# A change to a kernel

A Trainium2 kernel in raw Bass. Each change is traced through the code before it is run; then its result is given, and at the end why.

## The inputs

From the reference program:

~~~python
D_MODEL = 1024
BATCH = 1
SEQ = 512
DEPTH = 2
CHUNK = 64
Q_BLOCK = 128
MIX_WIDTH = D_MODEL
FOX_HEADS = 8
FOX_HEAD_DIM = 64
FOX_WIDTH = FOX_HEADS * FOX_HEAD_DIM
RET_HEADS = 4
RET_HEAD_DIM = 128
RET_WIDTH = RET_HEADS * RET_HEAD_DIM
IN_WIDTH = 3 * FOX_WIDTH + FOX_HEADS + 4 * RET_WIDTH
ROPE_BASE = 10000.0
N_GROUPS = 4
EXPERTS_PER_GROUP = 8
N_EXPERTS = N_GROUPS * EXPERTS_PER_GROUP
TOP_K_INNER = 2
D_EXPERT = D_MODEL // 2
DISPATCH_BLOCK = 128
RMS_EPS = 1e-6
kernel_name = 'hybrid_fox_retnet_hmoe_trunk'
_drawn_inputs = setup_inputs
def setup_inputs(seed: int = 0) -> dict:
    key = jax.random.key(seed)
    ks = jax.random.split(key, 14)
    f32 = jnp.float32
    def nrm(k, shape, scale):
        return jax.random.normal(k, shape, f32) * scale
    return {
        'x': nrm(ks[0], (BATCH, SEQ, D_MODEL), 1.0),
        'norm_mix_w': 1.0 + nrm(ks[1], (DEPTH, D_MODEL), 0.1),
        'w_in': nrm(ks[2], (DEPTH, D_MODEL, IN_WIDTH), D_MODEL ** -0.5),
        'fox_forget_b': jax.random.uniform(ks[3], (DEPTH, FOX_HEADS), f32, 1.0, 3.0),
        'w_out': nrm(ks[4], (DEPTH, MIX_WIDTH, D_MODEL), MIX_WIDTH ** -0.5),
        'norm_ffn_w': 1.0 + nrm(ks[5], (DEPTH, D_MODEL), 0.1),
        'w_router_group': nrm(ks[6], (DEPTH, D_MODEL, N_GROUPS), D_MODEL ** -0.5),
        'b_router_group': nrm(ks[7], (DEPTH, N_GROUPS), 0.01),
        'w_router_expert': nrm(ks[8], (DEPTH, D_MODEL, N_EXPERTS), D_MODEL ** -0.5),
        'b_router_expert': nrm(ks[9], (DEPTH, N_EXPERTS), 0.01),
        'w_expert_gate': nrm(ks[10], (DEPTH, N_EXPERTS, D_MODEL, D_EXPERT), D_MODEL ** -0.5),
        'w_expert_up': nrm(ks[11], (DEPTH, N_EXPERTS, D_MODEL, D_EXPERT), D_MODEL ** -0.5),
        'w_expert_down': nrm(ks[12], (DEPTH, N_EXPERTS, D_EXPERT, D_MODEL), D_EXPERT ** -0.5),
        'norm_final_w': 1.0 + nrm(ks[13], (D_MODEL,), 0.1),
    }
def setup_inputs(seed=0):
    import zlib
    import numpy as np
    out = dict(_drawn_inputs(seed))
    spreads = {}
    factors = {'b_router_group': 3.272}
    for name, (base, spread) in spreads.items():
        noise = np.random.default_rng([zlib.crc32(name.encode()), seed]).standard_normal(out[name].shape)
        drawn = base * np.exp(spread * noise) if base else spread * noise
        out[name] = __import__('jax').numpy.asarray(drawn.astype(out[name].dtype))
    for name, factor in factors.items():
        out[name] = (out[name] * factor).astype(out[name].dtype)
    return out
~~~

## The kernel

This version passes the check below. Parts that the changes do not touch are left out, as marked.

~~~python
import numpy as np
import concourse.bass as bass
from concourse import mybir
from contextlib import ExitStack
F32 = mybir.dt.float32
F32R = mybir.dt.float32r
I16 = mybir.dt.int16
I32 = mybir.dt.int32
ALU = mybir.AluOpType
ACT = mybir.ActivationFunctionType
AX = mybir.AxisListType
P = 128
DEPTH, T, D = 2, 512, 1024
NT = T // P
KC = D // P
FH, FD = 8, 64
RH, RD = 4, 128
CHUNK = 64
NG, EPG, TOPK = 4, 8, 2
NE = NG * EPG
# ... lines 21 to 24 left out
SLOTS = 64
# ... lines 26 to 29 left out
NMORE = NOV + NOV % 2
NCOL = NE + NMORE
# ... lines 32 to 34 left out
RING = 3
# ... lines 36 to 65 left out
XF0 = OH0 + 2 * T
# ... lines 67 to 71 left out
RA0, RB2 = XT0, HF0 + 2 * 512
# ... lines 73 to 84 left out
def const_layout():
    parts = [("ident", P), ("mask", P), ("ones", P), ("lower", P), ("slot", P),
             ("g", NG), ("o", EPG), ("over", MAXBLK - 1), ("step", MAXBLK - 1), ("blk", NMORE),
             ("row", TOPK * NT), ("x", NE), ("off", 1), ("eps", 1), ("one", 1), ("head", FH)]
    at, out = 0, {}
# ... lines 90 to 94 left out
def constants():
# ... lines 96 to 116 left out
    half = RD // 2
# ... lines 118 to 121 left out
    lg = np.log(1.0 - 2.0 ** (-5.0 - np.arange(RH)))
# ... lines 123 to 138 left out
def steps(layer):
# ... lines 140 to 153 left out
    first = 1 + 8 + 3
# ... lines 155 to 171 left out
    last = [("PT", FH - 2), ("PT", FH - 1)]
# ... lines 173 to 178 left out
    out += [("RV", 0), ("ws", 3)] + [("RS", 2, j) for j in range(NT)] + [("ml", 3)]
    out += [("RV", 1), ("RN", 0), ("mh", 4), ("ws", 4)] + [("RS", 3, j) for j in range(NT)] + [("ml", 4)]
# ... lines 181 to 198 stand in the diff
def banks():
    acc, uses, where = 0, [0] * 8, {}
    for s in STEPS_OF[0] + [("more",)]:
        kind = s[0]
        if kind in ("gate", "mh", "ml", "ws", "T", "rs", "fv"):
# ... lines 204 to 211 stand in the diff
            elif s[1] == 0:
                made = [(("v", "rv", t), t) for t in range(NT)]
            else:
                made = []
            for name, b in made:
# ... lines 217 to 230 left out
        elif kind == "lg":
            s, b = s[:2], (2, 3, 6, 7)[s[1]]
        elif kind == "fT":
# ... lines 234 to 241 stand in the diff
            b = 6
        elif kind == "more":
            b = 2
        elif kind in ("begin", "wp", "wo"):
            b = s[1] % 2 if s[2] else s[1]
        elif s not in where:
# ... lines 248 to 254 left out
def trunk_kernel(nc, x, norm_mix_w, w_in, fox_forget_b, w_out, norm_ffn_w, w_router_group, b_router_group,
                 w_router_expert, b_router_expert, w_expert_gate, w_expert_up, w_expert_down, norm_final_w,
                 const, rope, decay, number, out):
    with ExitStack() as ctx:
# ... lines 259 to 263 left out
        area = sb("area", [P, AREA])
# ... lines 265 to 278 left out
        slot_tok = sb("slot_tok", [P, NCOL])
        slot_w = sb("slot_w", [P, NCOL])
# ... lines 281 to 284 left out
        def k(name):
            return kst[:, CONST[name][0]:CONST[name][1]]
        def at(start, n, parts=P):
            return area[0:parts, start:start + n]
        def split(name, start, shape):
            return nc.alloc_sbuf_tensor_at(name, [P, *shape], F32R, offset=area_base + 4 * start)
# ... lines 291 to 300 left out
        rv = at(RV0, NT * 512).rearrange("p (t n) -> p t n", t=NT)
# ... lines 302 to 307 left out
        wo = [at(WO0 + i * KC * 512, KC * 512).rearrange("p (c n) -> p c n", c=KC) for i in range(2)]
# ... lines 309 to 315 left out
        xn2 = [at(start, D) for start in XN0]
        wexp = [(at(s * EXPERT, 2 * KC * DE).rearrange("p (g c n) -> p g c n", g=2, c=KC),
# ... lines 318 to 323 stand in the diff
        y_hi = [split(f"y_hi{i}", YH0 + i * 1024, [512]) for i in range(2)]
        y_lo = [split(f"y_lo{i}", YH0 + i * 1024 + 512, [512]) for i in range(2)]
        onehot = [split(f"onehot{i}", OH0 + i * T, [T]) for i in range(2)]
        negc = at(TA0, T, FH)
        free = [MX0]
        def rt(*shape):
            n = int(np.prod(shape))
            v = at(free[0], n)
            free[0] += n
            if len(shape) == 1:
                return v
            names = "abcd"[:len(shape)]
            return v.rearrange(f"p ({' '.join(names)}) -> p {' '.join(names)}",
                               **{c: s for c, s in zip(names, shape)})
        def rt_one_pass(name, *shape):
# ... lines 339 to 354 stand in the diff
        cnt = rt(NE)
        ovc, cum, ovb = rt(NE), rt(NE), rt(NE)
        cmp_ov = rt(NE, MAXBLK - 1)
        hot_w = at(free[0], TOPK * NT * NE).rearrange("p (a b) -> p a b", b=NE)
        rsel = rt(TOPK, NT, NE)
# ... lines 360 to 368 left out
        wbig = rt(512).rearrange("p (j h s) -> p j h s", j=4, h=2)
        wbig_flat = wbig.rearrange("p j h s -> p (j h s)")
        assert free[0] <= PB0
        bank = [ctx.enter_context(nc.psum_tensor(f"bank{i}", [P, 512], F32)) for i in range(8)]
        more_bank = bank[WHERE[("more",)][0]][:, 256:512]
        full = [sem(f"bank{i}_full") for i in range(8)]
        freed = [sem(f"bank{i}_free") for i in range(8)]
# ... lines 376 to 412 left out
        s_rin = sem("router_exp_asked")
# ... lines 414 to 417 left out
        s_first_hot = sem("first_expert_one_hots_ready")
# ... lines 419 to 422 left out
        s_w = [[sem(f"slot{s}_{n}_loaded") for n in ("gate", "up", "down")] for s in range(RING)]
        s_gat = [sem(f"rows_gathered{i}") for i in range(3)]
        s_xtf, s_xt = sem("block_transposed"), sem("block_input_ready")
        s_gh = sem("expert_gate_done")
        s_gu, s_sg, s_h = sem("gate_up_done"), sem("silu_done"), sem("hidden_ready")
# ... lines 428 to 443 left out
        def result(name, layer):
            b, n = WHERE[name]
            return b, layer * USES[b] + n + 1
        def is_full(eng, name, layer):
            b, n = result(name, layer)
            eng.wait_ge(full[b], n)
        def is_taken(eng, name, layer):
            b, n = result(name, layer)
            eng.wait_ge(freed[b], 2 * n)
        def may_fill(eng, name, layer):
            b, n = result(name, layer)
            if not isinstance(n, int) or n > 1:
                eng.wait_ge(freed[b], 2 * (n - 1))
# ... lines 457 to 464 stand in the diff
        @block.sync
        def _(sp):
# ... lines 467 to 502 left out
            def load_rows(layer, e, slot, i):
                weight = (w_expert_gate, w_expert_up)[i]
                sp.dma_start(wexp[slot][0][:, i, :, :].rearrange("p c n -> p (c n)"),
                             weight[layer, e, :, :].rearrange("(p c) n -> p (c n)", p=P)).then_inc(s_w[slot][i], 16)
# ... lines 507 to 509 left out
            def load_down(layer, e, slot):
                sp.dma_start(wexp[slot][1].rearrange("p (b j) n -> p b (j n)", b=2), down_rows(layer, e)
                             ).then_inc(s_w[slot][2], 16)
            for layer in range(DEPTH):
# ... lines 514 to 553 left out
                def load_expert(e, slot):
                    for i, used in enumerate((s_gh, s_gu)):
                        sp.wait_ge(used, e + (layer * NE - RING + 1))
                        load_rows(layer, e, slot, i)
                    sp.wait_ge(s_yf, e + (layer * NE - RING + 1))
# ... lines 559 to 592 left out
        def _(pool):
            for layer in range(DEPTH):
                for n in range(NU):
# ... lines 596 to 599 left out
                    elif UNITS[n] == ("ff",):
                        nc.gpsimd.tensor_tensor(w_hi[g % CUT][:, :, 32:32 + FH], slab[g % RAW][:, :, 0:FH],
                                                w_hi[g % CUT][:, :, 0:FH].bitcast(F32), ALU.subtract).then_inc(s_wlo, 1)
                    else:
                        nc.gpsimd.tensor_tensor(w_lo[g % CUT][:, :, :], slab[g % RAW],
                                                w_hi[g % CUT][:, :, :].bitcast(F32), ALU.subtract).then_inc(s_wlo, 1)
# ... lines 606 to 609 left out
                for q in range(KC):
                    half, c = q // 4, 2 * (q % 4)
                    pool.wait_ge(s_woh, layer * KC + q + 1)
                    nc.gpsimd.tensor_tensor(wo_lo[half][:, c:c + 2, :], wo[half][:, c:c + 2, :],
                                            wo_hi[half][:, c:c + 2, :].bitcast(F32), ALU.subtract).then_inc(s_wol, 1)
                for t in range(NT):
                    pool.wait_ge(s_xn2, layer * NT + t + 1)
# ... lines 617 to 623 stand in the diff
                pool.wait_ge(freed[b], 2 * n - 1)
                for t in range(NT):
                    pool.wait_ge(s_rows[t], 16 * (layer + 1))
                def gather(e):
# ... lines 628 to 643 stand in the diff
                            nc.gpsimd.tensor_copy(gcur[:, 0:1], gath[:, bass.ds(j + NE, 1)]).then_inc(o["idx"], 1)
                            pool.wait_ge(o["idx"], j + 1)
                            pool.sem_inc(s_passed, 1)
                            pool.indirect_dma_start(out=xg[0], out_offset=None, in_=rows_dram,
# ... lines 648 to 650 left out
                            pool.sem_inc(s_passed, 1)
# ... lines 652 to 660 left out
        def _(act):
            chain = [0]
            def link(ins):
                chain[0] += 1
                ins.then_inc(s_act, 1)
                act.wait_ge(s_act, chain[0])
# ... lines 667 to 680 left out
            for layer in range(DEPTH):
                def split_slab(n, layer=layer):
                    g = layer * NU + n
                    act.wait_ge(s_slab[g % RAW], 16 * (g // RAW + 1))
                    nc.scalar.activation(w_hi[g % CUT][:, :, :], slab[g % RAW], ACT.Copy).then_inc(s_whi, 1)
# ... lines 686 to 691 left out
                for s in STEPS_OF[layer]:
# ... lines 693 to 708 left out
                    elif kind == "rb":
                        b, n = result(s, layer)
                        is_full(act, s, layer)
                        nc.scalar.activation(rows_rstd, bank[b][:, :], ACT.Copy).then_inc(freed[b], 2)
                    elif kind == "ff":
                        if layer == 0:
                            for i, name in enumerate(("lower", "ones")):
                                nc.scalar.activation(sums[:, i, :], k(name), ACT.Copy).then_inc(s_sums, 1)
                            nc.scalar.activation(head[:, :], k("head"), ACT.Copy).then_inc(s_sums, 1)
# ... lines 718 to 771 left out
                    elif kind == "PT":
# ... lines 773 to 775 left out
                        nc.scalar.activation(probT[h % 2][:, tblk(j):tblk(j) + T - P * j], bank[b][:, P * j:T], ACT.Copy
                                             ).then_inc(freed[b], 2)
                    elif kind == "PV" and s[2] == NT - 1:
# ... lines 779 to 781 left out
                        nc.scalar.activation(mixed[:, m, :], bank[b][:, :], ACT.Copy).then_inc(freed[b], 2)
# ... lines 783 to 787 left out
                    elif kind == "mh":
# ... lines 789 to 793 left out
                        nc.scalar.activation(mix_hi[:, m, :], mixed[:, m, :], ACT.Copy).then_inc(s_mh, 1)
# ... lines 795 to 817 left out
                    elif kind == "wo":
# ... lines 819 to 827 left out
                        nc.scalar.activation(xn2[t].rearrange("p (h j q) -> p h j q", h=2, j=4),
                                             xres[:, t, :].rearrange("p (q h j) -> p h j q", h=2, j=4), ACT.Copy,
                                             scale=stat[:, 16 + t:17 + t]).then_inc(s_xn2, 1)
                    elif kind == "fT" and s[2] == 0:
                        b, n = result(s, layer)
# ... lines 833 to 838 stand in the diff
                                act.wait_ge(s_vm, layer * 6 + (0 if kind == "fv" else 3) + s[1] + 1)
# ... lines 840 to 848 stand in the diff
                    act.wait_ge(s_gh, layer * NE + e + 1)
                    nc.scalar.activation(sg, bank[0][:, 0:256], ACT.Silu).then_inc(s_sg, 1)
                def high_part(e):
                    act.wait_ge(s_yf, layer * NE + e + 1)
                    nc.scalar.activation(y_hi[e % 2][:, :], bank[3][:, :], ACT.Copy, scale=slot_w[:, e:e + 1]
# ... lines 854 to 863 left out
                with act.If(n_more > 0):
                    with act.Fori(0, NOV) as j:
                        with act.If(n_more > j):
                            act.wait_ge(o["gate_up"], j + 1)
                            nc.scalar.activation(sg, bank[0][:, 0:256], ACT.Silu).then_inc(o["silu"], 1)
                            act.wait_ge(o["down"], j + 1)
                            nc.scalar.activation(y_hi[0][:, :], bank[1][:, :], ACT.Copy,
                                                 scale=slot_w[:, bass.ds(j + NE, 1)]).then_inc(o["out_hi"], 1)
# ... lines 872 to 881 left out
        def _(dve):
            chain = [0]
            def link(ins):
                chain[0] += 1
                ins.then_inc(s_dve, 1)
                dve.wait_ge(s_dve, chain[0])
            tt, ts, red = nc.vector.tensor_tensor, nc.vector.tensor_scalar, nc.vector.tensor_reduce
            def over(v, n):
                return v.unsqueeze(1).broadcast_to([P, n, v.shape[1]])
            def each(v, n):
                return v.unsqueeze(len(v.shape)).broadcast_to([*v.shape, n])
# ... lines 893 to 897 left out
            def rows_of(layer, name, c0, c1):
                b, n = result(name, layer)
                is_full(dve, name, layer)
                found = (bank[b] if name == ("table",) else more_bank)[:, 0:c1 - c0]
                ts(gath[:, c0:c1], found, k("off"), None, ALU.add).then_inc(freed[b], 1)
                return ts(slot_tok[:, c0:c1], found, float(EMPTY), None, ALU.add)
            def weigh(layer):
# ... lines 905 to 909 left out
                tt(hot_w, a12f.rearrange("p k t e -> p (k t) e"), each(wk.rearrange("p k t -> p (k t)"), NE), ALU.mult
                   ).then_inc(s_wtin, 1)
            def slot_weights(layer):
                b, n = result(("wtab",), layer)
                is_full(dve, ("wtab",), layer)
# ... lines 915 to 924 stand in the diff
                link(red(own_group, gfi, AX.X, ALU.min))
                link(ts(pen, k("g"), own_group, NEG, ALU.not_equal, ALU.mult))
                link(tt(near.rearrange("p (g e) -> p g e", g=NG), e_log, each(pen, EPG), ALU.add))
                link(red(top, near, AX.X, ALU.max))
# ... lines 929 to 950 stand in the diff
                    own = slice(NT * c, NT * (c + 1))
                    tt(hot_slot[:, own, :], over(k("slot"), NT), each(p_rank[:, own], P), ALU.is_equal
                       ).then_inc(s_hots, 1)
                tt(hot_exp[:, :, :], a12f.rearrange("p k t e -> p (k t) e"), each(k("row"), NE), ALU.mult
# ... lines 955 to 957 left out
                nc.vector.tensor_copy(cnt, bank[b][:, 0:NE]).then_inc(freed[b], 2)
# ... lines 959 to 962 left out
                rows_of(layer, ("table",), 0, NE).then_inc(freed[b], 1)
# ... lines 964 to 978 left out
            def further(layer):
# ... lines 980 to 997 left out
                tt(hot_more[:, :, :], cmp_col, each(k("row"), NMORE), ALU.mult).then_inc(s_morein, 1)
# ... lines 999 to 1002 left out
            for layer in range(DEPTH):
# ... lines 1004 to 1007 left out
                for s in STEPS_OF[layer]:
                    kind = s[0]
                    if kind == "T":
# ... lines 1011 to 1014 left out
                        for i in range(4):
                            c, own = 4 * half + i, slice(P * t, P * (t + 1))
                            nc.vector.scalar_tensor_tensor(out=h_lo[:, c, own],
                                                           in0=bank[2 * (t % 2) + half][:, P * i:P * (i + 1)],
                                                           scalar=nmw[:, layer, c:c + 1], in1=h_hi[:, c, own].bitcast(F32),
                                                           op0=ALU.mult, op1=ALU.subtract).then_inc(s_hlo, 1)
                        if layer == 0 and (t, half) == (0, 1):
                            dve.wait_ge(s_whi, 1)
                            tt(w_lo[0][:, :, :], slab[0], w_hi[0][:, :, :].bitcast(F32), ALU.subtract).then_inc(s_wlo, 1)
# ... lines 1024 to 1077 left out
                    elif kind == "gate":
# ... lines 1079 to 1084 left out
                        g, buf, done = rg[:, i, :], tmp[i % 2], layer * RH + i + 1
                        stt = nc.vector.scalar_tensor_tensor
                        if s[2] == 0:
# ... lines 1088 to 1090 left out
                            stt(out=buf, in0=g, scalar=-1.0, in1=g, op0=ALU.mult, op1=ALU.min).then_inc(s_gabs, 1)
                        elif s[2] == 1:
                            dve.wait_ge(s_gln, done)
                            stt(out=buf, in0=g, scalar=0.0, in1=buf, op0=ALU.min, op1=ALU.subtract
                                ).then_inc(s_glog, 1)
                        else:
                            dve.wait_ge(s_gexp, done)
                            tt(g, g, buf, ALU.mult).then_inc(s_gate, 1)
                    elif kind == "S":
# ... lines 1100 to 1109 left out
                        for h, row in heads:
                            b, n = result(("S", h, qb), layer)
                            dve.wait_ge(s_exp, row)
                            dve.sem_inc(freed[b], 2)
# ... lines 1114 to 1116 left out
                            ts(pr, pr, share, None, ALU.mult).then_inc(s_prob, 1)
                    elif kind == "RS":
# ... lines 1119 to 1123 left out
                        tt(prob[r % 2][:, tblk(j):tblk(j) + T - P * j], bank[b][:, P * j:T], dk[:, r, 0:T - P * j],
                           ALU.mult).then_inc(freed[b], 2)
# ... lines 1126 to 1130 left out
                    elif kind == "RN":
# ... lines 1132 to 1134 left out
                        dve.sem_inc(freed[b], 2)
# ... lines 1136 to 1138 left out
                    elif kind == "RV":
# ... lines 1140 to 1146 left out
                        tt(probT[0][:, T * (r % 2):T * (r % 2 + 1)], bank[b][:, :], rg[:, r, :], ALU.mult
                           ).then_inc(freed[b], 2)
                    elif kind == "wo":
# ... lines 1150 to 1153 left out
                        tt(xs, xs, bank[b][:, :], ALU.add).then_inc(freed[b], 2)
                        if half:
                            is_taken(dve, ("wo", t, 0), layer)
                            is_taken(dve, s, layer)
                            dve.sem_inc(s_xmid, 1)
                    elif kind == "fT" and s[2]:
                        t = s[1]
                        b, n = result(s, layer)
                        is_full(dve, s, layer)
# ... lines 1163 to 1179 stand in the diff
                        is_full(dve, s, layer)
# ... lines 1181 to 1191 stand in the diff
                              bank[1][:, 0:256].rearrange("p (q j) -> p j q", j=2), ALU.mult)
                def low_part(e, weight, found=3):
                    return nc.vector.scalar_tensor_tensor(out=y_lo[e % 2][:, :], in0=bank[found][:, :], scalar=weight,
# ... lines 1195 to 1198 left out
                def hidden(e):
# ... lines 1200 to 1204 left out
                    dve.wait_ge(s_gu, g)
# ... lines 1206 to 1214 left out
                    slot_one_hot(e, slot_tok[:, e:e + 1]).then_inc(s_oh, 1)
# ... lines 1216 to 1220 left out
                def result_low(e):
                    dve.wait_ge(s_yh, layer * NE + e + 1)
                    low_part(e, slot_w[:, e:e + 1]).then_inc(s_yl, 1)
# ... lines 1224 to 1233 left out
                for e in range(NE - 1):
                    if e == 3:
# ... lines 1236 to 1238 left out
                        dve.sem_inc(freed[b], 1)
                        dve.sem_inc(s_more, 1)
# ... lines 1241 to 1247 left out
                with dve.If(n_more > 0):
                    with dve.Fori(0, NOV) as j:
                        with dve.If(n_more > j):
                            dve.wait_ge(o["xt_full"], j + 1)
                            tt(at(XT0, 512), bank[0][:, :], wbig_flat, ALU.mult).then_inc(o["xt"], 1)
# ... lines 1253 to 1259 left out
                            low_part(0, slot_w[:, bass.ds(j + NE, 1)], 1).then_inc(o["out_lo"], 1)
                            for part in range(2):
# ... lines 1262 to 1268 left out
                                dve.sem_inc(o["added_half"], 1)
                            dve.sem_inc(o["added"], 1)
# ... lines 1271 to 1276 left out
        def _(pe):
            mm, tr = nc.tensor.matmul, nc.tensor.transpose
            ident = k("ident")
# ... lines 1280 to 1291 left out
            def unread(b, *widths):
                for n in widths:
                    mm(bank[b][:, 0:n], ident, kst[:, 0:n], start=True, stop=True)
# ... lines 1295 to 1316 left out
            for layer in range(DEPTH):
                srow = layer * FH * NT
                for s in STEPS_OF[layer]:
                    kind = s[0]
                    if kind in ("gate", "mh", "ml", "ws", "rs", "table", "wtab") or kind == "fv" and s[1] < 3:
                        continue
# ... lines 1323 to 1329 stand in the diff
                        name, first = ("wo", *s[1:3]), s[3] == 0
                    else:
                        name, first = s, kind != "wo"
                    if kind not in ("S", "V", "fv", "rv", "T"):
# ... lines 1334 to 1358 left out
                    elif kind in ("fv", "rv"):
                        pe.wait_ge(s_wlo, layer * NU + UNITS.index(s) + 1)
                        for t in range(NT):
# ... lines 1362 to 1364 left out
                            if s[1] == 3:
                                last.then_inc(full[WHERE[("v", kind, t)][0]], 1)
# ... lines 1367 to 1387 left out
                    elif kind == "S":
# ... lines 1389 to 1402 left out
                        for h, _, rows in pair:
                            mm(bank[2 + h % 2][:, 0:width], head[rows, h:h + 1].broadcast_to([32 + FH, P]),
                               forget[rows, 0:width], start=False, stop=True).then_inc(full[2 + h % 2], 1)
# ... lines 1406 to 1467 left out
                    elif kind == "rank":
# ... lines 1469 to 1474 left out
                        last = mm(o[:, 0:NE], sums[:, 0, :], chosen[:, t, :], start=(t == 0), stop=True)
                    elif kind == "count":
                        for t in range(NT):
                            last = mm(o[:, 0:NE], sums[:, 1, :], chosen[:, t, :], start=(t == 0), stop=(t == NT - 1))
# ... lines 1479 to 1494 stand in the diff
                        done = True
                    if done:
# ... lines 1497 to 1503 stand in the diff
                    pe.wait_ge(s_tabin, layer + 1)
                    table(bank[b], hot_exp, NE, TOPK * layer).then_inc(full[b], 1)
                def weights_by_expert():
                    b, n = result(("wtab",), layer)
                    may_fill(pe, ("wtab",), layer)
# ... lines 1509 to 1520 stand in the diff
                        last = tr(bank[0][:, P * j:P * (j + 1)], xg[e % 3][:, P * j:P * (j + 1)], ident)
                    last.then_inc(s_xtf, 1)
# ... lines 1523 to 1528 left out
                def spread_block(e, tiles):
# ... lines 1530 to 1532 left out
                    for t in tiles:
                        for half in range(2):
                            u = spread_use(layer, e, t)
                            if u > 1:
                                pe.wait_ge(s_sa[2 * (t % 2) + half], u - 1)
# ... lines 1538 to 1549 stand in the diff
                                          start=(c == 0), stop=(c == KC - 1))
                        if before is not None and i == 0:
                            last.then_inc(s_gh, 1)
                    return last
# ... lines 1554 to 1563 left out
                    return last
                def per(i):
                    return len(range(i, NE, RING))
# ... lines 1567 to 1578 stand in the diff
                    if e == 1:
                        pe.wait_ge(s_morein, layer + 1)
                        table(more_bank, hot_more, NMORE)
                    if e == 2:
                        weight_table(more_bank[:, NMORE:2 * NMORE], hot_more_w
                                     ).then_inc(full[WHERE[("more",)][0]], 1)
                    if e:
# ... lines 1586 to 1592 stand in the diff
                    down(i).then_inc(s_yf, 1)
                    if e and e < NE - 1:
# ... lines 1595 to 1605 left out
                with pe.If(n_more > 0):
                    for i in range(4):
                        pe.wait_ge(s_sa[i], spread_use(layer, NE - 2, NT - 1))
                    with pe.Fori(0, NOV) as j:
                        with pe.If(n_more > j):
# ... lines 1611 to 1614 left out
                            pe.wait_ge(o["xt"], j + 1)
                            pe.wait_ge(o["weights"], (j + 1) * 48)
                            gate_up(0).then_inc(o["gate_up"], 1)
# ... lines 1618 to 1656 left out
~~~

## The check

Each version is built for the chip and then run in the instruction-level simulator with its race detector on. The run must end, and the outputs must be finite and agree with the reference within bounds. A version can fail by a data race, a semaphore race, a deadlock, NaN or inf, wrong values, a read of memory that it has not written, or a refusal by the build. The simulator fills memory that was never written with NaN and refuses most reads of bytes that still belong to an earlier tile. The race detector takes semaphore waits and drains, with what follows from them, as order. Queue order serves between TensorE's matmuls and transposes, except in the row-tile case below; on another engine it does not order a compute instruction's write after an earlier compute instruction's read, whatever the distance. It also counts as data races, when nothing orders them, two engines on one PSUM bank and 32-partition quadrant, reads included; two matmuls from different row tiles of one tiling mode into one bank and quadrant; and two Pool instructions in which different Q7 cores both read or both write the same 16 partitions, the cores being counted from each operand's start partition. A wait on an engine's compute instruction covers its earlier compute instructions. Most reads of SBUF or PSUM bytes last written under another tensor's name are refused, padding included.

## Change 1, to the kernel above

~~~diff
--- before.py
+++ after.py
@@ -181,18 +181,15 @@
     out += [("RV", 2), ("RN", 1), ("mh", 5), ("ws", 5), ("ml", 5)]
     out += [("RV", 3), ("RN", 2), ("ws", 6), ("mh", 6), ("ml", 6), ("begin", 0, 0), ("RN", 3), ("ws", 7)]
     out += [("begin", 1, 0), ("mh", 7), ("ml", 7), ("begin", 2, 0), ("begin", 3, 0)]
-    out += [("wo", 0, 0), ("wo", 1, 0), ("fT", 0, 0), ("wo", 2, 0), ("fT", 1, 0), ("lg", 0, 0)]
-    out += [("wo", 3, 0), ("fT", 2, 0), ("lg", 1, 0)]
-    between = [[("fT", 3, 0), ("lg", 2, 0)], [("lg", 3, 0)], []]
+    out += [("wo", 0, 0), ("wo", 1, 0), ("fT", 0, 0), ("wo", 2, 0), ("fT", 1, 0), ("wo", 3, 0), ("lg", 0, 0), ("fT", 2, 0)]
+    between = [[("lg", 1, 0), ("fT", 3, 0)], [("lg", 2, 0)], [("lg", 3, 0)]]
     for t in range(1, NT):
-        between += [[("fT", t - 1, 1)],
-                    [("rank", t - 2), ("lg", t - 1, 1)] if t > 1 else [("lg", t - 1, 1)],
-                    [("xb", t - 2)] if t > 1 else []]
+        between += [[("fT", t - 1, 1)], [("rank", t - 2), ("lg", t - 1, 1)] if t > 1 else [("lg", t - 1, 1)], []]
     for n, small in enumerate(between):
         out += [("wp", n // 3, 1, n % 3), *small]
         if n % 3 == 2:
             out += [("wo", n // 3, 1)]
-    out += [("rank", 2), ("fT", 3, 1), ("xb", 2), ("lg", 3, 1), ("rank", 3), ("xb", 3), ("count",)]
+    out += [("xb", 0), ("fT", 3, 1), ("xb", 1), ("lg", 3, 1), ("rank", 2), ("rank", 3), ("xb", 2), ("xb", 3), ("count",)]
     out += [("table",), ("wtab",)]
     return out
 STEPS_OF = [steps(layer) for layer in range(DEPTH)]
@@ -204,8 +201,10 @@
             continue
         if kind in ("begin", "wp"):
             s = ("wo", *s[1:3])
-        if kind in ("S", "V", "rv"):
-            if kind == "S":
+        if kind in ("S", "V", "rv", "xb"):
+            if kind == "xb":
+                made = {0: [(("xb", 0), 3), (("xb", 1), 6)], 3: [(("xt", 0), 5), (("xt", 1), 7)]}.get(s[1], [])
+            elif kind == "S":
                 made = [(("S", 2 * s[1] + i, s[2]), 2 + i) for i in range(2)]
             elif kind == "V":
                 made = [(("v", "fv", s[1]), 4 + s[1])] if s[2] == 0 else []
@@ -234,8 +233,6 @@
             b = 4 + s[1] % 2
         elif kind in ("rank", "count"):
             b = 2
-        elif kind == "xb":
-            s, b = ("xb",), 3
         elif kind == "table":
             b = 4
         elif kind == "wtab":
@@ -318,6 +315,7 @@
                  at(s * EXPERT + 2 * KC * DE, (DE // P) * D).rearrange("p (c n) -> p c n", n=D))
                 for s in range(RING)]
         xg = [at(start, 512) for start in (XF0, XG0, XG0 + 512)]
+        two_rows = [at(XF0 + i * 512, 512) for i in range(2)]
         xT = at(XT0, 512).rearrange("p (j h s) -> p j h s", j=4, h=2)
         sg, hh = at(SG0, 256), at(HH0, 256)
         hx = at(HX0, 256).rearrange("p (j h s) -> p j h s", j=2, h=2)
@@ -339,16 +337,18 @@
             start = -(-free[0] // 8) * 8
             free[0] = start + int(np.prod(shape))
             return split(name, start, list(shape))
-        lgt = at(RA0, NT * (NG + NE)).rearrange("p (a b) -> p a b", a=NT)
-        chosen = split("chosen", RA0 + 144, [NT, NE])
-        hot_first = [at(RA0 + 304 + t * SLOTS, SLOTS) for t in range(NT - 1)] + [rt(SLOTS)]
-        in1, in2, pen, gfi = (at(RA0 + 496 + 4 * i, 4) for i in range(4))
+        chosen = split("chosen", RA0, [NT, NE])
+        lgt = at(RA0 + 128, NG + NE)
+        in1, in2, pen, gfi = (at(RA0 + 168 + 4 * i, 4) for i in range(4))
+        other = at(RA0 + 184, NE)
         rank = at(RB2, NT * NE).rearrange("p (a b) -> p a b", a=NT)
-        near, other, o1 = (at(RB2 + 128 + NE * i, NE) for i in range(3))
+        hot_two = [at(start, 2 * SLOTS) for start in (RA0 + 216, RA0 + 344, RB2 + 128)] + [rt(2 * SLOTS)]
+        near, gs = slot_w[:, 0:NE], slot_w[:, NE:NE + NT * NG].rearrange("p (a b) -> p a b", a=NT)
+        o1 = slot_tok[:, 0:NE]
+        assert NE + NT * NG <= NCOL
         gmax, m1, m2 = (stat[:, 20 + 4 * i:24 + 4 * i] for i in range(3))
         own_group = rowsum[:, 8:9]
         cmp_blk = rt(NOV, NE)
-        gs = rt(NT, NG)
         a12 = rt(TOPK, NT, NG, EPG)
         gsum, ed, wden = (rt(NT) for _ in range(3))
         wk = rt(TOPK, NT)
@@ -457,8 +457,12 @@
         def turned(layer, t, half):
             return NT * 2 * layer + 2 * t + half + 1
         def gathered(layer, e):
-            count = [len(range(i or 3, NE, 3)) for i in range(3)]
-            return 16 * (layer * count[e % 3] + e // 3 + (e % 3 > 0))
+            first = (RING, RING + 1, 2)[e % RING]
+            return 16 * (layer * len(range(first, NE, RING)) + (e - first) // RING + 1)
+        def block_turned(layer, e):
+            return layer * (NE - 2) + e - 1
+        def input_part(layer, e):
+            return layer * (NE + 1) + e + 2
         def spread_use(layer, e, t):
             return 2 * (layer * NE + e) + t // 2 + 1
         block = ctx.enter_context(nc.Block())
@@ -617,7 +621,7 @@
                     dst = rows_dram.rearrange("(h r) n -> r h n", h=2)[t * P:(t + 1) * P, :, :]
                     pool.dma_start(dst, xn2[t].rearrange("p (h n) -> p h n", h=2)).then_inc(s_rows[t], 16)
                 pool.wait_ge(s_rows[0], 16 * (layer + 1))
-                is_full(pool, ("xb",), layer)
+                is_full(pool, ("xb", 0), layer)
                 nc.gpsimd.memset(at(XG0, 2 * 512), 0.0).then_inc(s_xgz, 1)
                 pool.wait_ge(s_xgz, layer + 1)
                 b, n = result(("table",), layer)
@@ -628,16 +632,18 @@
                     pool.indirect_dma_start(out=xg[e % 3], out_offset=None, in_=rows_dram,
                                             in_offset=bass.IndirectOffsetOnAxis(ap=gath[:, e:e + 1], axis=0),
                                             bounds_check=2 * T - 1, oob_is_err=False).then_inc(s_gat[e % 3], 16)
-                for e in range(1, RING):
-                    gather(e)
+                gather(2)
                 for e in range(RING, NE):
-                    pool.wait_ge(s_xtf, layer * NE + e - RING + 1)
+                    if e == RING:
+                        is_full(pool, ("xt", 0), layer)
+                    elif e - RING >= 2:
+                        pool.wait_ge(s_xtf, block_turned(layer, e - RING))
                     pool.sem_inc(s_passed, 1)
                     gather(e)
                 o = ov[layer]
                 pool.wait_ge(s_more, layer + 1)
                 n_more = pool.value_load(ovn[0:1, 0:1], min_val=0, max_val=NOV)
-                pool.wait_ge(s_xtf, layer * NE + NE - 1)
+                pool.wait_ge(s_xtf, block_turned(layer, NE - 1))
                 with pool.If(n_more > 0):
                     with pool.Fori(0, NOV) as j:
                         with pool.If(n_more > j):
@@ -833,6 +839,10 @@
                         is_full(act, s, layer)
                         nc.scalar.activation(hT2[s[1] % 2], bank[b][:, :].rearrange("p (c t) -> p c t", c=4), ACT.Copy
                                              ).then_inc(freed[b], 2)
+                    elif s == ("xb", NT - 1):
+                        b, n = result(("xb", 1), layer)
+                        is_full(act, ("xb", 1), layer)
+                        nc.scalar.activation(two_rows[1], bank[b][:, :], ACT.Copy).then_inc(freed[b], 2)
                     if s in UNITS and UNITS.index(s) + CUT < NU:
                         if kind in ("fv", "rv"):
                             if s[1] < 3:
@@ -840,9 +850,8 @@
                         else:
                             is_full(act, s, layer)
                         split_slab(UNITS.index(s) + CUT)
-                act.wait_ge(s_rin, 2 * layer + 1)
+                act.wait_ge(s_rin, (NT + 1) * (layer + 1))
                 nc.scalar.activation(ed, ed, ACT.Exp).then_inc(s_rexp, 1)
-                act.wait_ge(s_rin, 2 * layer + 2)
                 nc.scalar.activation(gs, gs, ACT.Exp).then_inc(s_rexp, 1)
                 act.preload_act_table_set("silu_and_others")
                 def silu(e):
@@ -915,10 +924,9 @@
                 nc.vector.tensor_copy(slot_w[:, 0:NE], bank[b][:, 0:NE]).then_inc(freed[b], 2)
                 is_taken(dve, ("wtab",), layer)
                 dve.sem_inc(s_wt, 1)
-            def choose(layer, t):
-                g_log, e_log = lgt[:, t, 0:NG], lgt[:, t, NG:].rearrange("p (g e) -> p g e", g=NG)
-                gm, top, second = (v[:, t:t + 1] for v in (gmax, m1, m2))
-                i1, i2 = in1[:, t:t + 1], in2[:, t:t + 1]
+            def choose_first(layer, t):
+                g_log, e_log = lgt[:, 0:NG], lgt[:, NG:].rearrange("p (g e) -> p g e", g=NG)
+                gm, top, i1 = gmax[:, t:t + 1], m1[:, t:t + 1], in1[:, t:t + 1]
                 stt = nc.vector.scalar_tensor_tensor
                 link(red(gm, g_log, AX.X, ALU.max))
                 link(stt(out=gfi, in0=g_log, scalar=gm, in1=k("g"), op0=ALU.is_equal, op1=ALU.mult))
@@ -929,22 +937,23 @@
                 link(stt(out=other, in0=near, scalar=top, in1=k("x"), op0=ALU.is_equal, op1=ALU.mult))
                 link(red(i1, other, AX.X, ALU.min))
                 link(ts(o1, k("x"), i1, None, ALU.is_equal))
+            def choose_second(layer, t):
+                second, i2 = m2[:, t:t + 1], in2[:, t:t + 1]
+                stt = nc.vector.scalar_tensor_tensor
                 link(stt(out=near, in0=o1, scalar=NEG, in1=near, op0=ALU.mult, op1=ALU.add))
                 link(red(second, near, AX.X, ALU.max))
                 link(stt(out=other, in0=near, scalar=second, in1=k("x"), op0=ALU.is_equal, op1=ALU.mult))
                 link(red(i2, other, AX.X, ALU.min))
                 stt(out=chosen[:, t, :], in0=k("x"), scalar=i2, in1=o1, op0=ALU.is_equal, op1=ALU.add
                     ).then_inc(s_hot, 1)
+                ts(gs[:, t, :], lgt[:, 0:NG], gmax[:, t:t + 1], None, ALU.subtract).then_inc(s_rin, 1)
             def first_rows(layer):
+                tt(ed, m2, m1, ALU.subtract).then_inc(s_rin, 1)
                 for kth, found in enumerate((in1, in2)):
                     link(tt(a12f[:, kth, :, :], over(k("x"), NT), each(found, NE), ALU.is_equal))
-                tt(ed, m2, m1, ALU.subtract).then_inc(s_rin, 1)
-                tt(gs, lgt[:, :, 0:NG], each(gmax, NG), ALU.subtract).then_inc(s_rin, 1)
-                b, n = result(("xb",), layer)
-                is_full(dve, ("xb",), layer)
-                for half in range(2):
-                    own = slice(256 * half, 256 * (half + 1))
-                    nc.vector.tensor_copy(xg[0][:, own], bank[b][:, own]).then_inc(freed[b], 1)
+                b, n = result(("xb", 0), layer)
+                is_full(dve, ("xb", 0), layer)
+                nc.vector.tensor_copy(two_rows[0], bank[b][:, :]).then_inc(freed[b], 2)
             def route(layer):
                 p_rank = picked(0, rank.unsqueeze(1).broadcast_to([P, TOPK, NT, NE]))
                 for c in range(TOPK):
@@ -1163,17 +1172,22 @@
                         nc.vector.tensor_copy(hT2[t % 2], bank[b][:, :].rearrange("p (c t) -> p c t", c=4)
                                               ).then_inc(freed[b], 2)
                         if t == NT - 1:
+                            choose_second(layer, t - 1)
                             nc.vector.tensor_copy(wbig, each(nfe[:, layer, :].rearrange("p (h j) -> p j h", h=2), SLOTS))
                     elif kind == "lg" and s[2]:
                         t = s[1]
                         b, n = result(s[:2], layer)
                         is_full(dve, s[:2], layer)
                         dve.wait_ge(s_rstd2, layer * NT + t + 1)
-                        nc.vector.scalar_tensor_tensor(out=lgt[:, t, :], in0=bank[b][:, 0:NG + NE],
+                        if t:
+                            dve.wait_ge(s_rin, (NT + 1) * layer + t)
+                        nc.vector.scalar_tensor_tensor(out=lgt, in0=bank[b][:, 0:NG + NE],
                                                        scalar=stat[:, 16 + t:17 + t], in1=rtb[:, layer, :],
                                                        op0=ALU.mult, op1=ALU.add).then_inc(freed[b], 2)
                         is_taken(dve, s[:2], layer)
-                        choose(layer, t)
+                        choose_first(layer, t)
+                        if t != NT - 2:
+                            choose_second(layer, t)
                     elif kind == "rank":
                         t = s[1]
                         b, n = result(s, layer)
@@ -1181,11 +1195,27 @@
                         dve.wait_ge(s_hot, layer * NT + t + 1)
                         link(nc.vector.tensor_copy(rank[:, t, :], bank[b][:, 0:NE]))
                         dve.sem_inc(freed[b], 2)
-                        ts(hot_first[t], k("slot")[:, 0:SLOTS], rank[:, t, 0:1], chosen[:, t, 0:1].bitcast(F32),
-                           ALU.is_equal, ALU.mult).then_inc(s_first_hot, 1)
+                        for e in range(2):
+                            ts(hot_two[t][:, SLOTS * e:SLOTS * (e + 1)], k("slot")[:, 0:SLOTS], rank[:, t, e:e + 1],
+                               chosen[:, t, e:e + 1].bitcast(F32), ALU.is_equal, ALU.mult).then_inc(s_first_hot, 1)
                 first_rows(layer)
                 def take_input(e):
-                    dve.wait_ge(s_xtf, layer * NE + e + 1)
+                    if e < 2:
+                        for h in range(2):
+                            b, n = result(("xt", h), layer)
+                            is_full(dve, ("xt", h), layer)
+                            found = bank[b][:, :].rearrange("p (j s) -> p j s", j=4)[:, :, SLOTS * e:SLOTS * (e + 1)]
+                            made = tt(xT[:, :, h, :], found, wbig[:, :, h, :], ALU.mult)
+                            if e == 0 or h:
+                                made.then_inc(s_xt, 1)
+                            else:
+                                link(made)
+                        if e:
+                            dve.wait_ge(s_xt, input_part(layer, e))
+                            for h in range(2):
+                                dve.sem_inc(freed[result(("xt", h), layer)[0]], 2)
+                        return
+                    dve.wait_ge(s_xtf, block_turned(layer, e))
                     tt(at(XT0, 512), bank[0][:, :], wbig_flat, ALU.mult).then_inc(s_xt, 1)
                 def gated_product():
                     return tt(hh.rearrange("p (j q) -> p j q", j=2), sg.rearrange("p (q j) -> p j q", j=2),
@@ -1323,7 +1353,7 @@
                     if kind in ("PV", "lg"):
                         name, first = ("O" if kind == "PV" else kind, s[1]), s[2] == 0
                     elif kind == "xb":
-                        name, first = ("xb",), s[1] == 0
+                        name, first = ("xb", 0), s[1] == 0
                     elif kind == "begin":
                         name, first = ("wo", *s[1:]), True
                     elif kind == "wp":
@@ -1479,16 +1509,21 @@
                     elif kind == "xb":
                         t = s[1]
                         pe.wait_ge(s_xn2, NT * layer + t + 1)
-                        pe.wait_ge(s_first_hot, NT * layer + t + 1)
+                        pe.wait_ge(s_first_hot, 2 * (NT * layer + t + 1))
+                        if t == 0:
+                            may_fill(pe, ("xb", 1), layer)
                         for half in range(2):
-                            last = mm(o[SLOTS * half:SLOTS * (half + 1), :], hot_first[t],
-                                      xn2[t][:, 512 * half:512 * (half + 1)], start=(t == 0), stop=(t == NT - 1))
+                            to = result(("xb", half), layer)[0]
+                            last = mm(bank[to][:, :], hot_two[t], xn2[t][:, 512 * half:512 * (half + 1)],
+                                      start=(t == 0), stop=(t == NT - 1))
+                            if t == NT - 1:
+                                last.then_inc(full[to], 1)
                     if kind == "PV":
                         done = s[2] == NT - 1
                     elif kind == "lg":
                         done = s[2] == 1
                     elif kind == "xb":
-                        done = s[1] == NT - 1
+                        done = False
                     elif kind in ("begin", "wp"):
                         done = False
                     else:
@@ -1497,7 +1532,7 @@
                         last.then_inc(full[b], 1)
                     if s == ("lg", NT - 1, 1):
                         is_taken(pe, ("wo", NT - 2, 1), layer)
-                        unread(0, 512, 512, 512, 512)
+                        unread(0, 512, 512, 512)
                 def slots_by_expert():
                     b, n = result(("table",), layer)
                     may_fill(pe, ("table",), layer)
@@ -1509,12 +1544,13 @@
                     pe.wait_ge(s_wtin, layer + 1)
                     weight_table(bank[b][:, 0:NE], hot_w).then_inc(full[b], 1)
                 def first_transpose():
-                    b, n = result(("xb",), layer)
-                    for j in range(4):
-                        if j % 2 == 0:
-                            pe.wait_ge(freed[b], 2 * n - 1 + j // 2)
-                        last = tr(bank[0][:, P * j:P * (j + 1)], xg[0][:, P * j:P * (j + 1)], ident)
-                    last.then_inc(s_xtf, 1)
+                    for h in range(2):
+                        b, n = result(("xt", h), layer)
+                        may_fill(pe, ("xt", h), layer)
+                        is_taken(pe, ("xb", h), layer)
+                        for j in range(4):
+                            last = tr(bank[b][:, P * j:P * (j + 1)], two_rows[h][:, P * j:P * (j + 1)], ident)
+                        last.then_inc(full[b], 1)
                 def input_transpose(e):
                     pe.wait_ge(s_gat[e % 3], gathered(layer, e))
                     for j in range(4):
@@ -1538,12 +1574,14 @@
                         made = list(spread(e % 2, t))
                         for half in range(2):
                             made[2 + half].then_inc(s_sf[2 * (t % 2) + half], 1)
-                def gate_up(slot, before=None):
+                def gate_up(slot, before=None, parts=False):
                     w = wexp[slot][0]
                     for i in range(2):
                         if before is not None:
                             before(i)
                         for c in range(KC):
+                            if parts and i == 0 and c == 4:
+                                pe.wait_ge(s_xt, input_part(layer, 0))
                             for half in range(2):
                                 last = mm(bank[i][SLOTS * half:SLOTS * (half + 1), 0:256],
                                           xT[:, c % 4, c // 4, :], w[:, i, c, 256 * half:256 * (half + 1)],
@@ -1567,12 +1605,12 @@
                 def expert(e):
                     i, g = e % RING, layer * NE + e + 1
                     loads = 16 * (layer * per(i) + e // RING + 1)
-                    pe.wait_ge(s_xt, g)
+                    pe.wait_ge(s_xt, input_part(layer, e) - (e == 0))
                     def ahead(part):
                         if part and e == NE - 1:
                             spread_block(e - 1, (0, 1))
                         pe.wait_ge(s_w[i][part], loads)
-                    gate_up(i, ahead).then_inc(s_gu, 1)
+                    gate_up(i, ahead, e == 0).then_inc(s_gu, 1)
                     if e == 0:
                         slots_by_expert()
                         weights_by_expert()
@@ -1586,7 +1624,7 @@
                         spread_block(e - 1, (0, 1) if e < NE - 1 else (2, 3))
                     pe.wait_ge(s_h, g)
                     hidden_transpose().then_inc(s_hxf, 1)
-                    if e < NE - 1:
+                    if 0 < e < NE - 1:
                         input_transpose(e + 1)
                     pe.wait_ge(s_hx, g)
                     pe.wait_ge(s_w[i][2], loads)
~~~

### Trace

1. The diff, in order.
- `steps`: `lg`, `fT`, `rank` and `xb` are reordered; all `xb` steps now come at the end.
- `banks`: ("xb",0) in bank 3, ("xb",1) in 6, ("xt",0) in 5, ("xt",1) in 7.
- Buffers: `two_rows` at XF0 and XF0+512; `chosen`, `lgt` (one tile), `in1`..`gfi`, `other` and `hot_two` move in the RA0/RB2 windows; `near` and `gs` lie in `slot_w`, `o1` in `slot_tok`.
- Counts: `gathered`, `block_turned`, `input_part`.
- Pool: gathers for experts 0 and 1 disappear; the waits change.
- ACT: copies bank 6 to `two_rows[1]`; one `s_rin` wait.
- DVE: `choose` is split; `hot_two`; `take_input` for e<2.
- PE: `xb`, `first_transpose`, the split wait in `gate_up`, one fewer filler matmul, no `input_transpose(1)`.

2. Step order and `hT2`. `hT2[0]` is filled by fT(0,0), read by lg(0,0), refilled by fT(2,0), read by lg(2,0), refilled by fT(0,1). In the new list lg(0,0) precedes fT(2,0), and `between[1]` holds lg(2,0) while fT(0,1) is in `between[3]`. For `hT2[1]`: lg(1,0) precedes fT(3,0), and lg(3,0) in `between[2]` precedes fT(1,1). Matmuls complete in program order, so the `full` count of each transpose covers the earlier reads. Closed.

3. Banks. lg uses 2, 3, 6, 7; wo(t,0) uses 0 to 3; wo(t,1) uses 0 and 1. lg(0,0) follows wo(2,0), and lg(1,0) follows wo(3,0). The xb groups open in 3 and 6 after lg(1,1) and lg(2,1); while they are open, fT(3,1) goes to 5, lg(3,1) to 7, rank(2) and rank(3) to 2. No second group clears their bits. The Trainium skill's PSUM page says a second opening matmul in the same bank and quadrant would spoil an open sum; none occurs. xt in 5 and 7 is numbered after fT(3,1) and lg(3). wtab in 6 is numbered after xb1, whose `freed[6]` rises by 2 with the ACT copy. Closed by `may_fill(pe, ("xb", 1), layer)` and the one in `first_transpose`.

4. Split choice. lg(0,1), lg(1,1) and lg(3,1) run both halves; lg(2,1) runs only the first, and fT(3,1) runs `choose_second(layer, 2)`. Does lg(3,1) overwrite `lgt` too early? It waits `s_rin` at 5·layer+3, and the third increment is tile 2's `gs` instruction. The same wait covers the unlinked read of `o1` in the `chosen` instruction, which precedes it. At t=1 the wait is 5·layer+1. With `ed` the layer makes 5, matching ACT's `(NT + 1) * (layer + 1)`. Closed.

5. `near`, `gs` and `o1` in the slot tables. Could `gs` run past the table? 16 columns after 32 give 48. The overflow maximum of 64-slot blocks from 1024 choices (at most 512 per expert) is 15, so NMORE would be 16 and NCOL 48; this agrees with the assert, though NOV's own line is left out. Layer 1 writes `slot_w` after layer 0's ACT reads: `result_low` waits `s_yh` for every expert. For overflow blocks the wait before `low_part` is left out, but that instruction subtracts the high part and so needs it. `slot_weights` writes columns 0:32 only after the choices, with links in `first_rows` between. Names agree, since both views belong to the same tensors.

6. RA0 window: `chosen` 0..128, `lgt` 128..164, indices 168..184, `other` 184..216, `hot_two` 216..344 and 344..472. All lie inside the 512 words of xT at XT0=RA0. Does `take_input(0)` overwrite live data? It waits for ("xt",0) full. PE increments that after the rank, count and xb matmuls. The DVE reads of `chosen` at rank(3) feed `s_first_hot`, which PE awaited. `in1` and `in2` are last read in linked instructions, in `first_rows`. Closed. `hot_two[2]` at RB2+128..256 reaches 32 words past the earlier end, and the next region's constant is left out; `hot_two[3]` less `gs` adds 48 words to `rt`, bounded by `assert free[0] <= PB0`, whose value is left out too.

7. `s_first_hot` rises 2 per tile, 8 per layer; xb(t) waits 2·(4·layer+t+1). xb(0) and xb(1) need rank(0) and rank(1), both earlier in the list. rank(2) needs fT(3,1), which PE issues first. DVE meets fT(3,1), lg(3,1), rank(2), rank(3) in the order that PE issues them. No cycle. ACT waits for ("xb",1) only at xb(3), and what feeds it is DVE and PE work that needs no later ACT step. Closed.

8. Values for experts 0 and 1. `hot_two[t]` is [128 tokens, 2·64], so partition 64e+s of bank 3 or 6 is slot s of expert e, with 512 features. The transposes put feature p, column 128j+64e+s in bank 5+2h. `take_input` picks `[:, :, 64e:64e+64]` into `xT[:, :, h, :]`, times `wbig[:, :, h, :]`. The gather path has row 64h+s, giving (j h s), so the layouts agree. Empty slots are zero sums. Shapes [P,4,64] match, and each operation has one PSUM input.

9. `two_rows`. `two_rows[0]` is xg[0]; gather(3) writes it after `is_full(pool, ("xt", 0), layer)`, so its transposes are over. `two_rows[1]` takes 512 words at XF0+512. Could that be xg[1] at XG0? Then the memset and gather(4), which has no wait of its own, would clash with the ACT copy and with the second transposes. The memset waits `s_rows[0]` and xb full, which fits XG0..XG0+1024 overlaying xn2[0], away from XF0. The lines that set XG0 are left out, so this cannot be decided; nothing printed shows overlap.

10. Gather counts. Transposes run for e=2..31, 30 per layer. gather(5) waits `block_turned(2)`=30·layer+1; gather(31) waits for 28, giving 27; the end waits 30. gather(4) writes xg[1], last read by block 31 of the earlier layer, which Pool awaited, and last zeroed under `s_xgz`. DMA counts: buffer 0 takes 3..30, buffer 1 4..31, buffer 2 2..29, ten each, and `gathered` gives 16·(10·layer+n). One gather is in flight per semaphore. Closed.

11. `s_xt`. e=0 increments twice, e=1 once (its first half is linked), the others once: 33 per layer. PE waits 33·layer+1, then +2 at c==4; e=1 waits +3, e=31 waits +33. h=1 is written while PE reads h=0, in disjoint bytes. Does `take_input(1)` overwrite xT while gate_up(0) reads? Its caller is left out, but the old form waited on a transpose that PE issues after `s_h` of expert 0, so it must follow the wait for `s_gu` in `hidden(0)`. Closed.

12. Banks 5 and 7 against `spread_block(0)`, whose banks are left out. It runs in expert 1 after PE's `s_xt` wait at +3. That count comes after both DVE reads of expert 1. `freed` rises by 2 after DVE waits for its own `s_xt`, once per layer. Bank 0's filler drops to three matmuls, unread; bank 1's last wo read precedes `s_xt` on DVE. Closed.

13. Weighing. No printed line gives a fault: counts, bank turns and layouts agree over both layers. The riskiest new access is the ACT write of `two_rows[1]`; its PE ordering is closed by `is_taken(pe, ("xb", h), layer)`, while the hidden neighbours of XF0+512 and RB2+256 leave a residue of doubt. The forecast is a pass.

Verdict before the run: it passes the check (chance of passing: 75 in 100).

### Result

The version passed the check. It also gave the right result on a Trainium2 chip.

## Why change 1 passed

A near version failed with a data race:

~~~text
RaceCondition: Single-core race (core 0)
WRITE(area) without proper synchronization with prior op READ(area) which is DVE instruction #322, but this WRITE is only synchronized with DVE instructions through #320.
Prior Instruction I-3403 : DVE TensorScalarPtr out=[dt.float32@slot_w_set+40:[[48, 128], [1, 4]]] in=[dt.float32@area_set+43136:[[46848, 128], [1, 4]], dt.float32@stat_set+22:[[32, 128], [1, 1]]] op0=AluOpType.subtract reverse0=False op1=AluOpType.bypass reverse1=False apply_transpose=False is_tensor_scalar_addr=False is_scalar_tensor_tensor=False is_tensor_tensor_scan=False negate_second_output=False  update:S[router_exp_asked]++1
[cut]
~~~

From that version to this one (the hunks that bear on the fault; 6 others are left out):

~~~diff
--- before.py
+++ after.py
@@ -1175,4 +1180,6 @@
                         is_full(dve, s[:2], layer)
                         dve.wait_ge(s_rstd2, layer * NT + t + 1)
+                        if t:
+                            dve.wait_ge(s_rin, (NT + 1) * layer + t)
                         nc.vector.scalar_tensor_tensor(out=lgt, in0=bank[b][:, 0:NG + NE],
                                                        scalar=stat[:, 16 + t:17 + t], in1=rtb[:, layer, :],
~~~

The place most likely to break is the single `lgt` tile, which the change makes all four token tiles share. `choose_second` ends with `ts(gs[:, t, :], lgt[:, 0:NG], ...)`, which is not linked. The next `lg` step overwrites `lgt` on the same engine. The check's rule decides: outside TensorE, queue order does not order a compute instruction's write after an earlier compute instruction's read.

The passing version has `if t: dve.wait_ge(s_rin, (NT + 1) * layer + t)`, and that `ts` increments `s_rin`.

The near version lacked this wait. Its message names the reader: input `area`, output `slot_w_set+40`, which is 32 + 4·2, and scalar `stat_set+22`, which is 20 + 2, so tile 2's `gs`. The message cuts off the writer; it is likely the `lgt` write of ("lg", 3, 1). Tile 2 is exposed because its second half runs at ("fT", 3, 1), directly before that step, and the hT2 copy that feeds the lg matmuls precedes it. Tiles 0 and 1 have a `wo` step in between, whose `is_taken` waits on later DVE reads. "Through #320" fits: the last linked instruction, then `chosen`, then #322.

The 48-column row of `slot_w` shows that `gs` fits in it. The chip run was also right.

The trace in hindsight. The forecast was right. Step 4 decided it: it asked whether ("lg", 3, 1) overwrites `lgt` too early and closed this with the wait at 5·layer+3, the same wait the near version lacked. Step 1 is wrong in one point: it says that the gathers for experts 0 and 1 disappear, but the old loop `for e in range(1, RING)` began at expert 1, so only expert 1's gather is removed. Step 13 ranked the ACT write of `two_rows[1]` as riskiest; the near run broke at `lgt` instead. Step 5's guess of 48 columns is confirmed by the message. Steps 6, 9, 11 and 12 leaned on left-out constants or callers; the pass settles that none of these made the check fail.

To carry over. When per-tile buffers become one shared tile on VectorE, find the last unlinked reader of each round and check that the next write comes after a wait on that reader or on a later VectorE compute instruction, or after a drain, especially where half a round is moved later.
